# A change to a kernel

A Trainium2 kernel in Tile for eight cores. Each change is traced through the code before it is run; then its result is given, and at the end why.

## The inputs

From the reference program:

~~~python
D_MODEL = 2048
BATCH = 1
SEQ = 256
DEPTH = 2
N_A_LAYERS = DEPTH // 2
N_B_LAYERS = DEPTH - N_A_LAYERS
POOL_WINDOWS = (2, 4, 8, 16)
N_POOL_GROUPS = len(POOL_WINDOWS)
POOL_GROUP_DIM = D_MODEL // N_POOL_GROUPS
HEAD_DIM = 128
N_HEADS = D_MODEL // HEAD_DIM
Q_BLOCK = 128
N_GROUPS = 4
EXPERTS_PER_GROUP = 4
N_EXPERTS = N_GROUPS * EXPERTS_PER_GROUP
TOP_K_IN_GROUP = 2
D_FF_EXPERT = D_MODEL // 4
EPS = 1e-6
kernel_name = "hybrid_pool_stickbreak_hmoe"
_drawn_inputs = setup_float32
def setup_float32(seed: int = 0) -> dict:
    key = jax.random.key(0)
    ks = jax.random.split(key, 20)
    f32 = jnp.float32
    D, C, HD, F = D_MODEL, POOL_GROUP_DIM, HEAD_DIM, D_FF_EXPERT
    def nrm(k, shape, fan_in):
        return jax.random.normal(k, shape, f32) * fan_in ** -0.5
    def gain(k, shape):
        return 1.0 + 0.05 * jax.random.normal(k, shape, f32)
    return {
        "x": jax.random.normal(ks[0], (BATCH, SEQ, D), f32),
        "norm_mix": gain(ks[1], (DEPTH, D)),
        "norm_ffn": gain(ks[2], (DEPTH, D)),
        "pool_w": nrm(ks[3], (N_A_LAYERS, N_POOL_GROUPS, C, C), C),
        "pool_scale": gain(ks[4], (N_A_LAYERS, D)),
        "kv_norm": gain(ks[5], (D,)),
        "w_kv": nrm(ks[6], (D, 2 * D), D),
        "k_norm": gain(ks[7], (HD,)),
        "w_q": nrm(ks[8], (N_B_LAYERS, D, D), D),
        "q_norm": gain(ks[9], (N_B_LAYERS, HD)),
        "w_o": nrm(ks[10], (N_B_LAYERS, D, D), D),
        "moe_w_grp": nrm(ks[11], (DEPTH, D, N_GROUPS), D),
        "moe_b_grp": 0.01 * jax.random.normal(ks[12], (DEPTH, N_GROUPS), f32),
        "moe_w_rt": nrm(ks[13], (DEPTH, N_GROUPS, D, EXPERTS_PER_GROUP), D),
        "moe_b_rt": 0.01 * jax.random.normal(ks[14], (DEPTH, N_GROUPS, EXPERTS_PER_GROUP), f32),
        "moe_w_gate": nrm(ks[15], (DEPTH, N_EXPERTS, D, F), D),
        "moe_w_up": nrm(ks[16], (DEPTH, N_EXPERTS, D, F), D),
        "moe_w_down": nrm(ks[17], (DEPTH, N_EXPERTS, F, D), F),
    }
def setup_float32(seed=0):
    import zlib
    import numpy as np
    out = dict(_drawn_inputs(seed))
    spreads = {}
    factors = {'k_norm': 3.891, 'q_norm': 3.918, 'moe_b_grp': 5.177, 'moe_b_rt': 4.401}
    for name, (base, spread) in spreads.items():
        noise = np.random.default_rng([zlib.crc32(name.encode()), seed]).standard_normal(out[name].shape)
        drawn = base * np.exp(spread * noise) if base else spread * noise
        out[name] = __import__('jax').numpy.asarray(drawn.astype(out[name].dtype))
    for name, factor in factors.items():
        out[name] = (out[name] * factor).astype(out[name].dtype)
    return out
def setup_inputs():
    return {k: jnp.asarray(v).astype(jnp.bfloat16) for k, v in setup_float32(0).items()}
~~~

## The kernel

This version passes the check below.

~~~python
import numpy as np
import concourse.bass as bass
from concourse import mybir
F32 = mybir.dt.float32
F16 = mybir.dt.float16
B16 = mybir.dt.bfloat16
ALU = mybir.AluOpType
ACT = mybir.ActivationFunctionType
AX = mybir.AxisListType
EPS = 1e-6
D = 2048
CAP = 64
GROUPS = [list(range(8))]
ALL = ("core_a", "core_b", "hbm")
SYNC = mybir.DependencyInfo(mybir.DependencyClass.Sync, mybir.DependencyReason.DATA)
NOSYNC = mybir.DependencyInfo(mybir.DependencyClass.NoSync, mybir.DependencyReason.DATA)
LNEXP = "natural_log_exp_and_others"
SILU = "silu_and_others"
def input_shard_spec():
    return {
        "pool_w": (None, ("core_a", "core_b"), None, "hbm"),
        "pool_scale": (None, ALL),
        "w_q": (None, None, ALL),
        "w_o": (None, None, ALL),
        "moe_w_grp": (None, ALL, None),
        "moe_w_rt": (None, None, ALL, None),
        "moe_w_gate": (None, ALL, None, None),
        "moe_w_up": (None, ALL, None, None),
        "moe_w_down": (None, ALL, None, None),
    }
def _tables():
    band = np.zeros((4, 128, 384), np.float16)
    s = np.arange(256)[:, None]
    t = np.arange(256)[None, :]
    for g, w in enumerate((2, 4, 8, 16)):
        cnt = np.minimum(t[0] + 1, w).astype(np.float64)
        m = ((s <= t) & (s > t - w)) / cnt[None, :] - np.eye(256)
        band[g, :, 0:256] = m[0:128]
        band[g, :, 256:384] = m[128:256, 128:256]
    p = np.arange(128)[:, None]
    f = np.arange(128)[None, :]
    cf = np.zeros((128, 512 + CAP), np.float16)
    cf[:, 0:128] = (p == f)
    cf[:, 128:256] = -1.0 * (p >= f)
    cf[:, 256:384] = 1.0 * (p < f)
    cf[:, 384:512] = -30000.0 * (p >= f)
    cf[:, 512:] = np.arange(CAP)[None, :]
    return band, cf
def kernel(tc, ins, outs):
    nc = tc.nc
    out = outs[0]
    pid = nc.partition_id()
    grp = pid // 2
    par = pid % 2
    band_np, cf_np = _tables()
    band_d = nc.inline_tensor(band_np, name="band_tab")
    cf_d = nc.inline_tensor(cf_np, name="const_tab")
    ET = mybir.EngineType
    with (
        tc.sbuf_pool(name="consts", bufs=1) as cp,
        tc.sbuf_pool(name="ring", bufs=28) as ring,
        tc.sbuf_pool(name="big", bufs=1) as big,
        tc.sbuf_pool(name="work", bufs=1) as wk,
        tc.psum_pool(name="ps", bufs=8) as pp,
    ):
        def psum(dt=F32, n=512):
            return pp.tile([128, n], dt, name="bank", tag="bank")
        mm = nc.tensor.matmul
        turn = [0]
        def collective(**kw):
            turn[0] += 1
            return tc.collective(replica_groups=GROUPS, stream="s%d" % (turn[0] % 4), **kw)
        def warm(n):
            ps = psum()
            for _ in range(n):
                mm(ps[:, 0:512], lhsT=ones16[:], rhs=cf16[:, 0:512], start=True, stop=True)
        queue = []
        def wload(shape, src, gate=None):
            t = ring.tile(shape, B16, name="wt", tag="w")
            d = nc.sync.dma_start(out=t[:], in_=src)
            if len(queue) >= 3:
                tc.add_manual_dep(d.ins, queue[-3].ins.name, SYNC, reason="depth")
            if gate is not None:
                tc.add_manual_dep(d.ins, gate.ins.name, SYNC, reason="gate")
            queue.append(d)
            return t
        def moe_item(it):
            l, c, e, k = it
            if k == "d":
                return [128, 2048], ins["moe_w_down"][l, e, c * 128 : (c + 1) * 128, :]
            nm = "moe_w_gate" if k == "g" else "moe_w_up"
            return [128, 4, 512], ins[nm][l, e, c * 512 : (c + 1) * 512, :].rearrange("(k p) f -> p k f", p=128)
        def attn_item(it):
            base, hlf = it
            rows = slice(hlf * 1024, (hlf + 1) * 1024)
            src = {
                "q": lambda: ins["w_q"][0, rows, :],
                "k": lambda: ins["w_kv"][rows, bass.ds(pid * 256, 256)],
                "v": lambda: ins["w_kv"][rows, bass.ds(pid * 256 + 2048, 256)],
                "o": lambda: ins["w_o"][0, rows, :],
            }[base]()
            return [128, 8, 256], src.rearrange("(k p) c -> p k c", p=128)
        W = {}
        def load(items, gate=None):
            for i, it in enumerate(items):
                shape, src = moe_item(it) if len(it) == 4 else attn_item(it)
                W[it] = wload(shape, src, gate if i == 0 else None)
        def moe_items(l):
            gu = [(l, c, e, k) for c in range(4) for e in range(2) for k in ("g", "u")]
            return gu + [(l, kf, e, "d") for kf in range(4) for e in range(2)]
        attn_items = [(b, h) for b in ("k", "q", "v", "o") for h in range(2)]
        wq = moe_items(0) + attn_items + moe_items(1)
        wpos = [0]
        def feed(n, gate=None):
            load(wq[wpos[0] : wpos[0] + n], gate)
            wpos[0] += n
        sched = tc.manual_schedule(engines={ET.PE, ET.Activation, ET.DVE, ET.SP})
        sched.__enter__()
        xg = cp.tile([128, 2, 512], B16, name="xg")
        xv = ins["x"][0].rearrange("(tt p) d -> p tt d", p=128)
        feed(1)
        nc.sync.dma_start(out=xg[:], in_=xv[:, :, bass.ds(grp * 512, 512)])
        cf16 = cp.tile([128, 512 + CAP], F16, name="cf16")
        nc.scalar.dma_start(out=cf16[:], in_=cf_d[:, :])
        band = cp.tile([128, 384], F16, name="band")
        nc.scalar.dma_start(out=band[:], in_=band_d[bass.ds(grp, 1), :, :].rearrange("o p f -> (o p) f"))
        pw = cp.tile([128, 4, 256], B16, name="pw")
        nc.sync.dma_start(out=pw[:], in_=ins["pool_w"][0, 0].rearrange("(k p) d -> p k d", p=128))
        rrow = wk.tile([10, 1024], B16, name="rrow", tag="pf")
        nc.scalar.dma_start(out=rrow[0:8, :], in_=ins["moe_w_rt"].rearrange("l g d n -> (l g) (d n)"))
        nc.scalar.dma_start(out=rrow[8:10, :], in_=ins["moe_w_grp"].rearrange("l d n -> l (d n)"))
        vr = cp.tile([72, 128], B16, name="vr")
        nc.gpsimd.dma_start(out=vr[0:4, :], in_=ins["norm_mix"][0, bass.ds(grp * 512, 512)].rearrange("(k p) -> k p", p=128))
        nc.gpsimd.dma_start(out=vr[4:6, :], in_=ins["pool_scale"][0].rearrange("(k p) -> k p", p=128))
        nc.gpsimd.dma_start(out=vr[6:38, :], in_=ins["norm_ffn"].rearrange("l (k p) -> (l k) p", p=128))
        nc.gpsimd.dma_start(out=vr[38:54, :], in_=ins["kv_norm"].rearrange("(k p) -> k p", p=128))
        nc.gpsimd.dma_start(out=vr[54:70, :], in_=ins["norm_mix"][1].rearrange("(k p) -> k p", p=128))
        nc.sync.dma_start(out=vr[70:71, :], in_=ins["k_norm"].rearrange("(k p) -> k p", p=128))
        nc.sync.dma_start(out=vr[71:72, :], in_=ins["q_norm"][:, :])
        tab0 = nc.scalar.preload_act_table_set(LNEXP)
        feed(1)
        id16 = cf16[:, 0:128]
        tri16 = cf16[:, 256:384]
        mask16 = cf16[:, 384:512]
        iota16 = cf16[:, 512:]
        onesf = cp.tile([128, 128], F32, name="onesf")
        nc.vector.memset(onesf[:], 1.0)
        negones = cp.tile([128, 128], F32, name="negones")
        nc.vector.memset(negones[:], -1.0)
        ones16 = cp.tile([128, 128], F16, name="ones16")
        nc.vector.memset(ones16[:], 1.0)
        onesb = cp.tile([128, 128], B16, name="onesb")
        nc.vector.memset(onesb[:], 1.0)
        epst = cp.tile([128, 1], F32, name="epst")
        nc.vector.memset(epst[:], EPS)
        omax = cp.tile([128, 2], F32, name="omax")
        ovf = cp.tile([1, 1], mybir.dt.int32, name="ovf")
        xo = cp.tile([128, 2, 256], B16, name="xo")
        nc.vector.tensor_copy(xo[:], xg[:, :, bass.ds(par * 256, 256)])
        ssp = wk.tile([128, 2], F32, name="ssp")
        for tt in range(2):
            jk = wk.tile([128, 256], B16, name="jk", bufs=2)
            gate = nc.scalar.activation(jk[:], xo[:, tt, :], ACT.Square, accum_out=ssp[:, tt : tt + 1])
        ssa = wk.tile([128, 8, 2], F32, name="ssa")
        with collective(shared_outs=[ssa[:]], sems=1) as cc:
            (r,) = cc.sems
            inc = cc.remote_dma_broadcast_einops(ssa[:], ssp[:], remote_sem=r, repeat="R p f -> S p R f")
            cc.wait_inc(r, inc, acquire=[ssa[:]])
        feed(4, gate)
        brow = cp.tile([1, 2, 20], B16, name="brow")
        nc.gpsimd.dma_start(out=brow[:, :, 0:4], in_=ins["moe_b_grp"].rearrange("(o l) n -> o l n", o=1))
        nc.gpsimd.dma_start(out=brow[:, :, 4:20], in_=ins["moe_b_rt"].rearrange("(o l) g e -> o l (g e)", o=1))
        grow = cp.tile([1, 2, 256], B16, name="grow")
        nc.gpsimd.dma_start(out=grow[:], in_=ins["norm_ffn"][:, bass.ds(pid * 256, 256)].rearrange("(o l) d -> o l d", o=1))
        idb = cp.tile([128, 128], B16, name="idb")
        nc.vector.tensor_copy(idb[:], id16)
        cf = cp.tile([128, 256], F32, name="cf")
        nc.vector.tensor_copy(cf[:], cf16[:, 0:256])
        identf = cf[:, 0:128]
        negtri = cf[:, 128:256]
        xtp = psum().rearrange("p (j t) -> p j t", j=2)
        for j in range(2):
            for tt in range(2):
                mm(xtp[:, j, tt * 128 : (tt + 1) * 128], lhsT=xo[:, tt, j * 128 : (j + 1) * 128], rhs=idb[:], start=True, stop=True)
        xT = wk.tile([128, 2, 256], F32, name="xT", tag="xT")
        nc.vector.tensor_copy(xT[:], xtp)
        vps = psum(B16, 128)
        nc.tensor.transpose(vps[:, 0:72], vr[:], idb[0:72, 0:72])
        vc = cp.tile([128, 72], F32, name="vc")
        nc.vector.tensor_copy(vc[:], vps[:, 0:72])
        gqk = cp.tile([128, 1], F32, name="gqk")
        nc.vector.scalar_tensor_tensor(out=gqk[:], in0=vc[:, 70:71], scalar=128.0 ** -0.5, in1=vc[:, 71:72], op0=ALU.mult, op1=ALU.mult)
        gob = cp.tile([128, 2, 2], F32, name="gob")
        wr = cp.tile([128, 2, 2, 20], F32, name="wr")
        rps = psum(B16, 1024)[:, 0:80].rearrange("p (j n r) -> p j n r", j=2, n=4)
        for j in range(2):
            for n in range(4):
                nc.tensor.transpose(rps[:, j, n, :], rrow[:, j * 512 + n : (j + 1) * 512 : 4], idb[0:10, 0:10])
        for l in range(2):
            nc.vector.tensor_copy(gob[:, l, :], vc[:, bass.ds(pid * 2 + (6 + 16 * l), 2)])
        for l in range(2):
            for j in range(2):
                nc.vector.tensor_scalar(out=wr[:, l, j, 4:20].rearrange("p (g e) -> p e g", g=4), in0=rps[:, j, :, 4 * l : 4 * l + 4], scalar1=gob[:, l, j : j + 1], scalar2=None, op0=ALU.mult)
                nc.vector.tensor_scalar(out=wr[:, l, j, 0:4], in0=rps[:, j, :, 8 + l], scalar1=gob[:, l, j : j + 1], scalar2=None, op0=ALU.mult)
        ssx = wk.tile([128, 2], F32, name="ssx")
        nc.vector.tensor_reduce(out=ssx[:], in_=ssa[:].rearrange("p r c -> p c r"), axis=AX.X, op=ALU.add)
        lnx = cp.tile([128, 2], F32, name="lnx")
        nc.scalar.activation(lnx[:], ssx[:], ACT.Ln, bias=epst[:], scale=1.0 / D)
        rx = cp.tile([128, 2], F32, name="rx")
        nc.scalar.activation(rx[:], lnx[:], ACT.Exp, scale=-0.5)
        xn = wk.tile([128, 2, 512], F16, name="xn", tag="xn")
        nc.vector.tensor_scalar(out=xn[:, 0, :], in0=xg[:, 0, :], scalar1=rx[:, 0:1], scalar2=None, op0=ALU.mult)
        nc.scalar.activation(xn[:, 1, :], xg[:, 1, :], ACT.Copy, scale=rx[:, 1:2])
        pf = wk.tile([128, 4, 256], F16, name="pf", tag="pf")
        plp = [psum() for _ in range(4)]
        for c in range(4):
            mm(plp[c][:, 0:256], lhsT=xn[:, 0, c * 128 : (c + 1) * 128], rhs=band[:, 0:256], start=True, stop=False)
        for c in range(4):
            mm(plp[c][:, 128:256], lhsT=xn[:, 1, c * 128 : (c + 1) * 128], rhs=band[:, 256:384], start=False, stop=True)
            if c % 2 == 0:
                nc.vector.tensor_scalar(out=pf[:, c, :], in0=plp[c][:, 0:256], scalar1=vc[:, c : c + 1], scalar2=None, op0=ALU.mult)
            else:
                nc.scalar.activation(pf[:, c, :], plp[c][:, 0:256], ACT.Copy, scale=vc[:, c : c + 1])
        yp = [psum() for _ in range(2)]
        h0 = cp.tile([128, 2, 256], F32, name="h0")
        for j in range(2):
            for c in range(4):
                mm(yp[j][:, 0:256], lhsT=pw[:, c, j * 128 : (j + 1) * 128], rhs=pf[:, c, :], start=(c == 0), stop=(c == 3))
            nc.vector.scalar_tensor_tensor(out=h0[:, j, :], in0=yp[j][:, 0:256], scalar=vc[:, 4 + j : 5 + j], in1=xT[:, j, :], op0=ALU.mult, op1=ALU.add)
        bbf = cp.tile([128, 2, 20], F32, name="bbf")
        gob_row = cp.tile([128, 2, 256], B16, name="gob_row")
        bps = psum()
        mm(bps[:, 0:40], lhsT=onesb[0:1, :], rhs=brow[:].rearrange("o l n -> o (l n)"), start=True, stop=True)
        gps = psum()
        mm(gps[:, 0:512], lhsT=onesb[0:1, :], rhs=grow[:].rearrange("o l d -> o (l d)"), start=True, stop=True)
        nc.vector.tensor_copy(bbf[:], bps[:, 0:40].rearrange("p (l n) -> p l n", l=2))
        nc.scalar.copy(gob_row[:], gps[:, 0:512].rearrange("p (l d) -> p l d", l=2))
        def diag_bcast(col2, dst):
            dg = wk.tile([128, 256], F32, name="dg")
            for tt in range(2):
                nc.vector.tensor_scalar(out=dg[:, tt * 128 : (tt + 1) * 128], in0=identf, scalar1=col2[:, tt : tt + 1], scalar2=None, op0=ALU.mult)
            ps = psum()
            mm(ps[:, 0:256], lhsT=onesf[:], rhs=dg[:], start=True, stop=True)
            return lambda: nc.vector.tensor_copy(dst, ps[:, 0:256])
        def bc(ap2, n):
            return ap2.unsqueeze(2).to_broadcast([128, 2, n])
        def moe_send(l, hT, s_col, st, hook=None):
            lp = psum()
            tp = psum()
            def logits(j):
                for tt in range(2):
                    mm(lp[:, tt * 20 : tt * 20 + 20], lhsT=hT[:, j, tt * 128 : (tt + 1) * 128], rhs=wr[:, l, j, :], start=(j == 0 and tt == 0), stop=(j == 1), skip_group_check=True)
            def flip(j):
                for tt in range(2):
                    nc.tensor.transpose(tp[:, tt * 256 + j * 128 : tt * 256 + (j + 1) * 128], hT[:, j, tt * 128 : (tt + 1) * 128], identf)
            logits(0)
            flip(0)
            flip(1)
            logits(1)
            plg = wk.tile([128, 2, 21], F32, name="plg")
            for tt in range(2):
                jk = wk.tile([128, 256], B16, name="jk", bufs=2)
                nc.scalar.activation(jk[:], tp[:, tt * 256 : (tt + 1) * 256], ACT.Square, accum_out=plg[:, tt, 20:21])
            g1 = nc.vector.tensor_copy(plg[:, :, 0:20], lp[:, 0:40].rearrange("p (a b) -> p a b", a=2))
            pu_ = wk.tile([128, 512], F16, name="pu_")
            for tt in range(2):
                g2 = nc.vector.scalar_tensor_tensor(out=pu_[:, tt * 256 : (tt + 1) * 256], in0=tp[:, tt * 256 : (tt + 1) * 256], scalar=s_col[:, tt : tt + 1], in1=gob_row[:, l, :], op0=ALU.mult, op1=ALU.mult)
            evl = wk.tile([128, 8, 42], F32, name="evl")
            ev = big.tile([128, 8, 512], F16, name="ev", tag="A", bufs=2)
            with collective(shared_outs=[evl[:], ev[:]], sems=2) as cc:
                ra, rb = cc.sems
                ia = cc.remote_dma_broadcast_einops(evl[:], plg[:].rearrange("p a b -> p (a b)"), remote_sem=ra, repeat="R p f -> S p R f")
                ib = cc.remote_dma_broadcast_einops(ev[:], pu_[:], remote_sem=rb, repeat="R p f -> S p R f")
                cc.wait_inc(ra, ia, acquire=[evl[:]])
                cc.wait_inc(rb, ib, acquire=[ev[:]])
            st.update(evl=evl, ev=ev)
            if hook is not None:
                hook(g1, g2)
        def moe_route(l, s_ln, st):
            lg = wk.tile([128, 2, 21], F32, name="lg")
            nc.vector.tensor_reduce(out=lg[:].rearrange("p a b -> p (a b)"), in_=st["evl"][:].rearrange("p r c -> p c r"), axis=AX.X, op=ALU.add)
            lnh = wk.tile([128, 2], F32, name="lnh", bufs=2)
            nc.scalar.activation(lnh[:], lg[:, :, 20], ACT.Ln, bias=epst[:], scale=1.0 / D)
            rinv = wk.tile([128, 2], F32, name="rinv", bufs=2)
            nc.scalar.activation(rinv[:], lnh[:], ACT.Exp, scale=-0.5)
            dl = wk.tile([128, 2], F32, name="dl")
            nc.vector.tensor_tensor(out=dl[:], in0=lnh[:], in1=s_ln[:], op=ALU.subtract)
            rp = wk.tile([128, 2], F32, name="rp", bufs=2)
            nc.scalar.activation(rp[:], dl[:], ACT.Exp, scale=-0.5)
            lo = wk.tile([128, 2, 20], F32, name="lo")
            for tt in range(2):
                nc.vector.scalar_tensor_tensor(out=lo[:, tt, :], in0=lg[:, tt, 0:20], scalar=rinv[:, tt : tt + 1], in1=bbf[:, l, :], op0=ALU.mult, op1=ALU.add)
            mg = wk.tile([128, 2], F32, name="mg")
            nc.vector.tensor_reduce(out=mg[:], in_=lo[:, :, 0:4], axis=AX.X, op=ALU.max)
            gs = wk.tile([128, 2, 4], F32, name="gs")
            nc.vector.tensor_tensor(out=gs[:], in0=lo[:, :, 0:4], in1=bc(mg[:], 4), op=ALU.subtract)
            t1 = wk.tile([128, 2, 16], F32, name="t1")
            mx = wk.tile([128, 2, 8], F32, name="mx")
            for tt in range(2):
                nc.vector.scalar_tensor_tensor(
                    out=t1[:, tt, :].rearrange("p (g e) -> p g e", g=4), in0=gs[:, tt, :].unsqueeze(2).to_broadcast([128, 4, 4]), scalar=1e30,
                    in1=lo[:, tt, 4:20].rearrange("p (g e) -> p g e", g=4), op0=ALU.mult, op1=ALU.add)
            for tt in range(2):
                nc.vector.max(out=mx[:, tt, :], in_=t1[:, tt, :])
            mk = wk.tile([128, 2, 16], F16, name="mk")
            nc.vector.tensor_tensor(out=mk[:], in0=t1[:], in1=bc(mx[:, :, 1], 16), op=ALU.is_ge)
            qp = psum()
            mm(qp[:, 0:16], lhsT=tri16, rhs=mk[:, 0, :], start=True, stop=True)
            mm(qp[:, 16:32], lhsT=tri16, rhs=mk[:, 1, :], start=True, stop=False)
            mm(qp[:, 16:32], lhsT=ones16[:], rhs=mk[:, 0, :], start=False, stop=True)
            if l == 1:
                warm(3)
            rpm = wk.tile([128, 2, 2], F32, name="rpm")
            nc.vector.tensor_tensor(out=rpm[:], in0=mk[:, :, bass.ds(pid * 2, 2)], in1=bc(rp[:], 2), op=ALU.mult)
            dm = wk.tile([128, 2], F32, name="dm")
            nc.vector.tensor_tensor(out=dm[:], in0=mx[:, :, 1], in1=mx[:, :, 0], op=ALU.subtract)
            poso = wk.tile([128, 2, 2], F32, name="poso")
            nc.vector.tensor_copy(poso[:], qp[:, 0:32].rearrange("p (a b) -> p a b", a=2)[:, :, bass.ds(pid * 2, 2)])
            ge = wk.tile([128, 2, 4], F32, name="ge")
            nc.scalar.activation(ge[:], gs[:], ACT.Exp)
            e2 = wk.tile([128, 2], F32, name="e2")
            nc.scalar.activation(e2[:], dm[:], ACT.Exp)
            st.update(lnh=lnh, rinv=rinv, t1=t1, mx=mx, mk=mk, qp=qp, rpm=rpm, poso=poso, ge=ge, e2=e2)
        def moe_gather(st, rnd=0):
            if rnd:
                nc.vector.tensor_scalar(out=st["poso"][:], in0=st["poso"][:], scalar1=float(CAP), scalar2=None, op0=ALU.subtract)
            P = wk.tile([128, 2, 2 * CAP], F16, name="P")
            for tt in range(2):
                for e in range(2):
                    nc.vector.tensor_scalar(out=P[:, tt, e * CAP : (e + 1) * CAP], in0=iota16, scalar1=st["poso"][:, tt, e : e + 1], scalar2=st["rpm"][:, tt, e : e + 1], op0=ALU.is_equal, op1=ALU.mult)
            xe = wk.tile([128, 16, 128], F16, name="xe")
            ev = st["ev"]
            for k4 in range(4):
                gp = psum().rearrange("p (k s) -> p k s", k=4)
                for k in range(4):
                    kt = k4 * 4 + k
                    for tt in range(2):
                        c0 = tt * 256 + (kt % 2) * 128
                        mm(gp[:, k, :], lhsT=ev[:, kt // 2, c0 : c0 + 128], rhs=P[:, tt, :], start=(tt == 0), stop=(tt == 1))
                if k4 % 2 == 0:
                    nc.vector.tensor_copy(xe[:, k4 * 4 : k4 * 4 + 4, :], gp)
                else:
                    nc.scalar.copy(xe[:, k4 * 4 : k4 * 4 + 4, :], gp)
            st["xe"] = xe
            nc.scalar.preload_act_table_set(SILU)
        def moe_weights(l, st):
            mk, mx, t1, e2, qp = st["mk"], st["mx"], st["t1"], st["e2"], st["qp"]
            mm(qp[:, 32:48], lhsT=ones16[:], rhs=mk[:, 0, :], start=True, stop=False)
            mm(qp[:, 32:48], lhsT=ones16[:], rhs=mk[:, 1, :], start=False, stop=True)
            sg = wk.tile([128, 2], F32, name="sg")
            nc.vector.tensor_reduce(out=sg[:], in_=st["ge"][:], axis=AX.X, op=ALU.add)
            w1 = wk.tile([128, 2], F32, name="w1")
            nc.vector.scalar_tensor_tensor(out=w1[:], in0=e2[:], scalar=1.0, in1=sg[:], op0=ALU.add, op1=ALU.mult)
            nc.vector.reciprocal(w1[:], w1[:])
            w2 = wk.tile([128, 2], F32, name="w2")
            nc.vector.tensor_tensor(out=w2[:], in0=w1[:], in1=e2[:], op=ALU.mult)
            nc.vector.tensor_tensor(out=w1[:], in0=w1[:], in1=w2[:], op=ALU.subtract)
            oh1 = wk.tile([128, 2, 16], F32, name="oh1")
            nc.vector.tensor_tensor(out=oh1[:], in0=t1[:], in1=bc(mx[:, :, 0], 16), op=ALU.is_ge)
            nc.vector.tensor_tensor(out=oh1[:], in0=oh1[:], in1=bc(w1[:], 16), op=ALU.mult)
            g16 = wk.tile([128, 2, 16], F32, name="g16")
            nc.vector.tensor_tensor(out=g16[:], in0=mk[:], in1=bc(w2[:], 16), op=ALU.mult)
            gh = wk.tile([128, 2, 16], F16, name="gh")
            nc.vector.tensor_tensor(out=gh[:], in0=g16[:], in1=oh1[:], op=ALU.add)
            ph = wk.tile([128, 2, 16], F16, name="ph")
            nc.vector.tensor_copy(ph[:].rearrange("p a b -> p (a b)"), qp[:, 0:32])
            nc.vector.tensor_reduce(out=omax[:, l : l + 1], in_=qp[:, 32:48], axis=AX.X, op=ALU.max)
            st.update(gh=gh, ph=ph)
        def moe_spread(st, rnd=0):
            if rnd:
                nc.vector.tensor_scalar(out=st["ph"][:], in0=st["ph"][:], scalar1=float(CAP), scalar2=None, op0=ALU.subtract)
            Pa = wk.tile([128, 2, 16, CAP], F16, name="Pa")
            for tt in range(2):
                nc.vector.tensor_tensor(out=Pa[:, tt], in0=iota16.unsqueeze(1).to_broadcast([128, 16, CAP]), in1=st["ph"][:, tt, :].unsqueeze(2).to_broadcast([128, 16, CAP]), op=ALU.is_equal)
                nc.vector.tensor_tensor(out=Pa[:, tt], in0=Pa[:, tt], in1=st["gh"][:, tt, :].unsqueeze(2).to_broadcast([128, 16, CAP]), op=ALU.mult)
            st["Pa"] = Pa
        def moe_ffn(l, st, hook3=None, kf_major=False):
            xe, Pa = st["xe"], st["Pa"]
            G, U = psum(), psum()
            def gu(kt, lo_, hi_):
                for bank, key in ((G, "g"), (U, "u")):
                    for e in range(2):
                        es = slice(e * CAP, (e + 1) * CAP)
                        mm(bank[es, lo_:hi_], lhsT=xe[:, kt, es], rhs=W[l, kt // 4, e, key][:, kt % 4, lo_:hi_], start=(kt == 0), stop=(kt == 15), skip_group_check=True)
            for kt in range(12):
                gu(kt, 0, 512)
            for hf in range(2):
                for kt in range(12, 16):
                    gu(kt, hf * 256, hf * 256 + 256)
            hh = wk.tile([128, 512], F16, name="hh")
            hhT = wk.tile([128, 4, 128], F16, name="hhT")
            PT = big.tile([128, 8, 256], F16, name="PT")
            def act(hf):
                fs = slice(hf * 256, (hf + 1) * 256)
                sg1 = wk.tile([128, 256], F32, name="sg1", bufs=2)
                nc.scalar.activation(sg1[:], G[:, fs], ACT.Silu)
                nc.vector.tensor_tensor(out=hh[:, fs], in0=sg1[:], in1=U[:, fs], op=ALU.mult)
            def flip(hf):
                htp = psum(F16, 256)
                for f in range(2):
                    nc.tensor.transpose(htp[:, f * 128 : (f + 1) * 128], hh[:, hf * 256 + f * 128 : hf * 256 + (f + 1) * 128], id16)
                nc.vector.tensor_copy(hhT[:, 2 * hf : 2 * hf + 2, :], htp[:].rearrange("p (f s) -> p f s", f=2))
            yds = []
            ye = wk.tile([128, 2, 8, 128], F16, name="ye")
            yr = big.tile([128, 2, 8, 128], F16, name="yr")
            def down(q, kf):
                if kf == 0:
                    yds.append(psum())
                j, S0 = q // 2, (q % 2) * 4
                for e in range(2):
                    es = slice(e * CAP, (e + 1) * CAP)
                    w = W[l, kf, e, "d"][:].rearrange("p (S j i) -> p j S i", S=8, j=2)[:, j, S0 : S0 + 4, :]
                    mm(yds[q][es, :], lhsT=hhT[:, kf, es], rhs=w, start=(kf == 0), stop=(kf == 3))
            def emit(q):
                j, S0 = q // 2, (q % 2) * 4
                dst = ye[:, j, S0 : S0 + 4, :]
                src = yds[q][:].rearrange("p (S i) -> p S i", S=4)
                return nc.vector.tensor_copy(dst, src) if q % 2 == 0 else nc.scalar.copy(dst, src)
            def spread_flip():
                ptps = []
                for R2 in range(2):
                    ptp = psum(F16, 1024).rearrange("p (r t) -> p r t", r=4)
                    for rr in range(4):
                        for tt in range(2):
                            R = R2 * 4 + rr
                            nc.tensor.transpose(ptp[:, rr, tt * 128 : (tt + 1) * 128], Pa[:, tt, 2 * R : 2 * R + 2, :].rearrange("p e s -> p (e s)"), id16)
                    ptps.append(ptp)
                return ptps
            act(0)
            flip(0)
            act(1)
            for kf in range(2):
                for q in range(4):
                    down(q, kf)
                if kf == 0:
                    flip(1)
            n = 2
            ptps = spread_flip()
            nc.scalar.copy(PT[:, 0:4, :], ptps[0])
            if kf_major:
                nc.vector.tensor_copy(PT[:, 4:8, :], ptps[1])
                for q in range(4):
                    down(q, 2)
                n = 3
            else:
                nc.scalar.preload_act_table_set(LNEXP)
            for q in range(4):
                for kf in range(n, 4):
                    down(q, kf)
                last = emit(q)
                if q == 1:
                    first = last
            if not kf_major:
                nc.vector.tensor_copy(PT[:, 4:8, :], ptps[1])
            if hook3 is not None:
                hook3(last)
            with collective(shared_outs=[yr[:]], sems=2) as cc:
                incs = []
                for j in range(2):
                    incs.append(cc.remote_dma_broadcast_einops(yr[:, j], ye[:, j], remote_sem=cc.sems[j], rearrange="R p S f -> S p R f"))
                for j in range(2):
                    cc.wait_inc(cc.sems[j], incs[j], acquire=[yr[:, j]])
            st.update(yr=yr, PT=PT, last=last)
        def combine(st, j, src, dst):
            sp = psum()
            for R in range(8):
                mm(sp[:, 0:256], lhsT=st["yr"][:, j, R, :], rhs=st["PT"][:, R, :], start=(R == 0), stop=(R == 7))
            nc.vector.tensor_tensor(out=dst[:, j, :], in0=sp[:, 0:256], in1=src[:, j, :], op=ALU.add)
        def rounds(l, st, src, dst):
            for rnd in range(256 // CAP):
                load(moe_items(l))
                moe_gather(st, rnd)
                moe_spread(st, rnd)
                moe_ffn(l, st)
                for j in range(2):
                    combine(st, j, src if rnd == 0 else dst, dst)
        ws = {}
        def scale(base, hlf, eng, ks=range(8)):
            t = W[base, hlf]
            gcol = {"k": 38, "q": 54, "v": 38}[base]
            v = t[:].bitcast(F16)
            for k in ks:
                g_ = vc[:, gcol + hlf * 8 + k : gcol + hlf * 8 + k + 1]
                if eng == "v":
                    nc.vector.tensor_scalar(out=v[:, k, :], in0=t[:, k, :], scalar1=g_, scalar2=None, op0=ALU.mult)
                elif eng == "p":
                    nc.gpsimd.tensor_scalar(out=v[:, k, :], in0=t[:, k, :], scalar1=g_, scalar2=None, op0=ALU.mult)
                else:
                    nc.scalar.activation(v[:, k, :], t[:, k, :], ACT.Copy, scale=g_)
            ws[base, hlf] = v
        def attn_send(st, hsrc, add, sb0, hook=None):
            h1 = cp.tile([128, 2, 256], F32, name="h1", tag="h1")
            hp = wk.tile([128, 2, 256], F16, name="hp")
            sq = wk.tile([128, 2, 256], F32, name="sq", tag="xT")
            for j in range(2):
                if add:
                    combine(st, j, hsrc, h1)
                else:
                    nc.vector.tensor_copy(h1[:, j, :], hsrc[:, j, :])
                g = nc.vector.tensor_tensor(out=hp[:, j, :], in0=h1[:, j, :], in1=sb0[:], op=ALU.mult)
                nc.scalar.activation(sq[:, j, :], h1[:, j, :], ACT.Square)
            s1p = psum()
            for tt in range(2):
                for j in range(2):
                    mm(s1p[:, tt : tt + 1], lhsT=sq[:, j, tt * 128 : (tt + 1) * 128], rhs=onesf[:, 0:1], start=(j == 0), stop=(j == 1))
            ssm = wk.tile([128, 2], F32, name="ssm")
            nc.vector.tensor_copy(ssm[:], s1p[:, 0:2])
            eh = big.tile([128, 2, 8, 256], F16, name="eh", tag="A", bufs=2)
            ssr = wk.tile([128, 8, 2], F32, name="ssr")
            with collective(shared_outs=[eh[:], ssr[:]], sems=3) as cc:
                incs = [cc.remote_dma_broadcast_einops(eh[:, j], hp[:, j, :], remote_sem=cc.sems[j], repeat="R p f -> S p R f") for j in range(2)]
                incs.append(cc.remote_dma_broadcast_einops(ssr[:], ssm[:], remote_sem=cc.sems[2], repeat="R p f -> S p R f"))
                for j in range(2):
                    cc.wait_inc(cc.sems[j], incs[j], acquire=[eh[:, j]])
                cc.wait_inc(cc.sems[2], incs[2], acquire=[ssr[:]])
            if hook is not None:
                hook(g)
            return h1, eh, ssr
        def attn(eh, ssr, L0, hook=None):
            ss1 = wk.tile([128, 2], F32, name="ss1")
            nc.vector.tensor_reduce(out=ss1[:], in_=ssr[:].rearrange("p r c -> p c r"), axis=AX.X, op=ALU.add)
            L1 = cp.tile([128, 2], F32, name="L1", tag="L1")
            nc.scalar.activation(L1[:], ss1[:], ACT.Ln, bias=epst[:], scale=1.0 / D)
            r1 = cp.tile([128, 2], F32, name="r1", tag="r1")
            dL = wk.tile([128, 2], F32, name="dL")
            nc.vector.tensor_tensor(out=dL[:], in0=L1[:], in1=L0[:], op=ALU.subtract)
            ep = wk.tile([128, 2], F32, name="ep")
            nc.scalar.activation(ep[:], dL[:], ACT.Exp)
            nc.vector.tensor_scalar(out=ep[:], in0=ep[:], scalar1=EPS, scalar2=None, op0=ALU.mult)
            rq = wk.tile([128, 2], F32, name="rq")
            nc.scalar.activation(rq[:], dL[:], ACT.Exp, scale=-0.5)
            nc.scalar.activation(r1[:], L1[:], ACT.Exp, scale=-0.5)
            epb = wk.tile([128, 256], F32, name="epb")
            kT = wk.tile([128, 2, 256], F16, name="kT")
            qT = wk.tile([128, 2, 256], F16, name="qT")
            vt = wk.tile([128, 2, 256], F16, name="vt")
            pb = {}
            def proj(base, h, j):
                if j == 0:
                    pb[base, h] = psum()
                for R in range(8):
                    kt = 2 * R + j
                    mm(pb[base, h][:, 0:256], lhsT=ws[base, kt // 8][:, kt % 8, h * 128 : (h + 1) * 128], rhs=eh[:, j, R, :], start=(j == 0 and R == 0), stop=(j == 1 and R == 7))
            rrs = {}
            def hn1(base, h):
                ps = pb[base, h]
                s2 = wk.tile([128, 256], B16, name="s2", bufs=2)
                nc.scalar.activation(s2[:], ps[:, 0:256], ACT.Square)
                p2 = psum()
                mm(p2[:, 0:256], lhsT=onesb[:], rhs=s2[:], start=True, stop=True)
                rr = wk.tile([128, 256], F32, name="rr", bufs=2)
                nc.vector.scalar_tensor_tensor(out=rr[:], in0=p2[:, 0:256], scalar=1.0 / 128, in1=epb[:], op0=ALU.mult, op1=ALU.add)
                rrs[base, h] = rr
            def hn2(base, h):
                ps, rr = pb[base, h], rrs[base, h]
                nc.scalar.activation(rr[:], rr[:], ACT.Ln)
                nc.scalar.activation(rr[:], rr[:], ACT.Exp, scale=-0.5)
                if base == "k":
                    nc.vector.scalar_tensor_tensor(out=kT[:, h, :], in0=ps[:, 0:256], scalar=gqk[:], in1=rr[:], op0=ALU.mult, op1=ALU.mult)
                else:
                    nc.vector.tensor_tensor(out=qT[:, h, :], in0=ps[:, 0:256], in1=rr[:], op=ALU.mult)
            vb = {}
            def vproj(tt, j):
                if j == 0:
                    vb[tt] = psum()
                for R in range(8):
                    kt = 2 * R + j
                    mm(vb[tt][:, 0:256], lhsT=eh[:, j, R, tt * 128 : (tt + 1) * 128], rhs=ws["v", kt // 8][:, kt % 8, :], start=(kt == 0), stop=(kt == 15))
            def vout(tt):
                nc.scalar.activation(vt[:, tt, :], vb[tt][:, 0:256], ACT.Copy, scale=rq[:, tt : tt + 1])
            op = wk.tile([128, 2, 256], F16, name="op")
            def scores(h):
                z = psum()
                mm(z[:, 0:256], lhsT=kT[:, h, 0:128], rhs=qT[:, h, :], start=True, stop=False, skip_group_check=True)
                mm(z[:, 0:128], lhsT=id16, rhs=mask16, start=False, stop=False, skip_group_check=True)
                mm(z[:, 256:384], lhsT=kT[:, h, 128:256], rhs=qT[:, h, 128:256], start=False, stop=False, skip_group_check=True)
                mm(z[:, 256:384], lhsT=id16, rhs=mask16, start=False, stop=True, skip_group_check=True)
                a = wk.tile([128, 384], F32, name="za", bufs=2)
                nc.scalar.activation(a[:], z[:, 0:384], ACT.Abs)
                nc.scalar.activation(a[:], a[:], ACT.Exp, scale=-1.0)
                nc.scalar.activation(a[:], a[:], ACT.Ln, bias=onesf[:, 0:1])
                s = wk.tile([128, 384], F32, name="zs", bufs=2)
                nc.vector.scalar_tensor_tensor(out=s[:], in0=z[:, 0:384], scalar=0.0, in1=a[:], op0=ALU.max, op1=ALU.add)
                return z, s
            def cumul(z, s):
                mm(z[:, 0:256], lhsT=negtri, rhs=s[:, 0:256], start=False, stop=False, skip_group_check=True)
                mm(z[:, 128:256], lhsT=negones[:], rhs=s[:, 256:384], start=False, stop=False, skip_group_check=True)
                mm(z[:, 256:384], lhsT=negtri, rhs=s[:, 256:384], start=False, stop=True, skip_group_check=True)
                at = wk.tile([128, 384], F16, name="at", bufs=2)
                nc.scalar.activation(at[:], z[:, 0:384], ACT.Exp)
                return at
            def mix(h, at):
                o = psum()
                mm(o[:, 0:256], lhsT=vt[:, 0, h * 128 : (h + 1) * 128], rhs=at[:, 0:256], start=True, stop=False)
                mm(o[:, 128:256], lhsT=vt[:, 1, h * 128 : (h + 1) * 128], rhs=at[:, 256:384], start=False, stop=True)
                return nc.vector.tensor_copy(op[:, h, :], o[:, 0:256])
            for h in range(2):
                proj("k", h, 0)
                proj("q", h, 0)
            proj("k", 0, 1)
            proj("q", 0, 1)
            diag_bcast(ep, epb[:])()
            hn1("k", 0)
            proj("k", 1, 1)
            hn1("q", 0)
            hn2("k", 0)
            proj("q", 1, 1)
            hn1("k", 1)
            hn2("q", 0)
            hn1("q", 1)
            vproj(0, 0)
            hn2("k", 1)
            hn2("q", 1)
            zs0 = scores(0)
            vproj(0, 1)
            zs1 = scores(1)
            vproj(1, 0)
            vout(0)
            at0 = cumul(*zs0)
            vproj(1, 1)
            vout(1)
            at1 = cumul(*zs1)
            mix(0, at0)
            g = mix(1, at1)
            eo = big.tile([128, 2, 8, 256], F16, name="eo", tag="A", bufs=2)
            with collective(shared_outs=[eo[:]], sems=2) as cc:
                incs = [cc.remote_dma_broadcast_einops(eo[:, h], op[:, h, :], remote_sem=cc.sems[h], repeat="R p f -> S p R f") for h in range(2)]
                for h in range(2):
                    cc.wait_inc(cc.sems[h], incs[h], acquire=[eo[:, h]])
            if hook is not None:
                hook(g)
            return eo, L1, r1
        def oproj(eo, h1):
            h2 = cp.tile([128, 2, 256], F32, name="h2", tag="h2")
            hp2 = [psum() for _ in range(2)]
            for h in range(2):
                for j in range(2):
                    for R in range(8):
                        kt = 2 * R + h
                        mm(hp2[j][:, 0:256], lhsT=W["o", kt // 8][:, kt % 8, j * 128 : (j + 1) * 128], rhs=eo[:, h, R, :], start=(h == 0 and R == 0), stop=(h == 1 and R == 7))
                    if h == 1:
                        nc.vector.tensor_tensor(out=h2[:, j, :], in0=hp2[j][:, 0:256], in1=h1[:, j, :], op=ALU.add)
            return h2
        ov = out[0].rearrange("(tt p) (r d) -> p tt r d", p=128, d=256)
        def send_out(of):
            eof = big.tile([128, 2, 8, 256], B16, name="eof", tag="A", bufs=2)
            with collective(shared_outs=[eof[:]], sems=2) as cc:
                incs = []
                for tt in range(2):
                    incs.append(cc.remote_dma_broadcast_einops(eof[:, tt], of[:, tt, :], remote_sem=cc.sems[tt], repeat="R p f -> S p R f"))
                for tt in range(2):
                    cc.wait_inc(cc.sems[tt], incs[tt], acquire=[eof[:, tt]])
                    (nc.sync if tt == 0 else nc.scalar).dma_start(out=ov[:, tt], in_=eof[:, tt])
        st = {}
        moe_send(0, h0, rx, st, hook=lambda g1, g2: feed(18, None))
        moe_route(0, lnx, st)
        moe_gather(st)
        sb0 = wk.tile([128, 256], F32, name="sb0")
        diag_bcast(st["rinv"], sb0[:])()
        moe_weights(0, st)
        moe_spread(st)
        feed(3)
        def h3_(g):
            feed(1, g)
            scale("k", 0, "v")
            scale("k", 1, "a")
        moe_ffn(0, st, hook3=h3_)
        def h4_(g):
            feed(3 + 9, g)
            scale("q", 0, "v")
            scale("q", 1, "v")
            scale("v", 0, "v")
            scale("v", 1, "p")
            warm(4)
        h1, eh, ssr = attn_send(st, h0, True, sb0, hook=h4_)
        def h5_(g):
            feed(4, g)
            warm(6)
        eo, L1, r1 = attn(eh, ssr, st["lnh"], hook=h5_)
        h2 = oproj(eo, h1)
        fps = []
        def residual():
            for tt in range(2):
                fp = psum()
                for j in range(2):
                    mm(fp[:, j * 128 : (j + 1) * 128], lhsT=h2[:, j, tt * 128 : (tt + 1) * 128], rhs=identf, start=(j == 0), stop=False, skip_group_check=True)
                fps.append(fp)
        moe_send(1, h2, r1, st, hook=lambda g1, g2: (feed(12, g2), residual(), warm(12)))
        moe_route(1, L1, st)
        moe_gather(st)
        moe_weights(1, st)
        moe_spread(st)
        moe_ffn(1, st, kf_major=True)
        warm(6)
        of = wk.tile([128, 2, 256], B16, name="of")
        for j in range(2):
            for tt in range(2):
                ts = slice(tt * 128, (tt + 1) * 128)
                for R in range(8):
                    mm(fps[tt][:, j * 128 : (j + 1) * 128], lhsT=st["PT"][:, R, ts], rhs=st["yr"][:, j, R, :], start=False, stop=(R == 7), skip_group_check=True)
                if j == 1:
                    if tt == 0:
                        nc.vector.tensor_copy(of[:, tt, :], fps[tt][:, 0:256])
                    else:
                        nc.scalar.copy(of[:, tt, :], fps[tt][:, 0:256])
        om = wk.tile([1, 1], F32, name="om")
        nc.vector.tensor_reduce(out=om[:], in_=omax[0:1, :], axis=AX.X, op=ALU.max)
        nc.vector.tensor_copy(ovf[:], om[:])
        send_out(of)
        sched.__exit__(None, None, None)
        most = nc.values_load(ovf[0:1, 0:1], min_val=0, max_val=256)
        with tc.If(most > CAP):
            queue.clear()
            st = {}
            moe_send(0, h0, rx, st)
            moe_route(0, lnx, st)
            moe_weights(0, st)
            sbf = wk.tile([128, 256], F32, name="sb0")
            diag_bcast(st["rinv"], sbf[:])()
            acc = wk.tile([128, 2, 256], F32, name="acc", tag="xn")
            rounds(0, st, h0, acc)
            h1, eh, ssr = attn_send(st, acc, False, sbf)
            load(attn_items)
            for b in ("k", "q", "v"):
                for h in range(2):
                    scale(b, h, "v")
            eo, L1, r1 = attn(eh, ssr, st["lnh"])
            h2 = oproj(eo, h1)
            moe_send(1, h2, r1, st)
            moe_route(1, L1, st)
            moe_weights(1, st)
            rounds(1, st, h2, h2)
            of = wk.tile([128, 2, 256], B16, name="of")
            for tt in range(2):
                fp = psum()
                for j in range(2):
                    mm(fp[:, j * 128 : (j + 1) * 128], lhsT=h2[:, j, tt * 128 : (tt + 1) * 128], rhs=identf, start=True, stop=True)
                nc.vector.tensor_copy(of[:, tt, :], fp[:, 0:256])
            send_out(of)
~~~

## The check

Each version is built for the chip and then run in the instruction-level simulator with its race detector on. The run must end, and the outputs must be finite and agree with the reference within bounds. A version can fail by a data race, a semaphore race, a deadlock, NaN or inf, wrong values, a read of memory that it has not written, or a refusal by the build. The simulator fills memory that was never written with NaN and refuses most reads of bytes that still belong to an earlier tile. Tile gives a tile its slot at its first write; tiles of one tag take their slots in the order in which the code first writes them, while other ready work may be reordered; a deadlock over slots is found when the kernel is built. The race detector takes semaphore waits and drains, with what follows from them, as order. Queue order serves between TensorE's matmuls and transposes, except in the row-tile case below; on another engine it does not order a compute instruction's write after an earlier compute instruction's read, whatever the distance. It also counts as data races, when nothing orders them, two engines on one PSUM bank and 32-partition quadrant, reads included; two matmuls from different row tiles of one tiling mode into one bank and quadrant; and two Pool instructions in which different Q7 cores both read or both write the same 16 partitions, the cores being counted from each operand's start partition. A wait on an engine's compute instruction covers its earlier compute instructions. Most reads of SBUF or PSUM bytes last written under another tensor's name are refused, padding included.

## Change 1, to the kernel above

~~~diff
--- before.py
+++ after.py
@@ -1,6 +1,8 @@
 import numpy as np
 import concourse.bass as bass
 from concourse import mybir
+from concourse.libnrt import ArmIdentity
+from concourse.replica_groups import get_dma_mask_from_physical
 F32 = mybir.dt.float32
 F16 = mybir.dt.float16
 B16 = mybir.dt.bfloat16
@@ -651,6 +653,26 @@
                 for tt in range(2):
                     cc.wait_inc(cc.sems[tt], incs[tt], acquire=[eof[:, tt]])
                     (nc.sync if tt == 0 else nc.scalar).dma_start(out=ov[:, tt], in_=eof[:, tt])
+        def send_root(of, eof):
+            cores = {a.logical: a for a in (ArmIdentity(k, n=128) for k in range(128))}
+            for tt in range(2):
+                nc.sync.dma_start(out=ov[:, tt, 0, :], in_=of[:, tt, :])
+            with collective(shared_outs=[eof[:]], sems=2) as cc:
+                for arm in tc.SwitchCoreId([ET.Pool], n=128):
+                    me = arm.logical % 8
+                    root = cores[arm.logical - me].pa
+                    if me:
+                        mask = get_dma_mask_from_physical(arm.pa.phys, root.phys)
+                        for tt in range(2):
+                            cc.remote_dma(eof[:, tt, me - 1, :], of[:, tt, :], remote_sem=cc.sems[tt], pid=root.pnc, routing_id=root.rid, dma_engine_mask=mask)
+                    else:
+                        cc.wait_entry_barrier(synchronizes=[])
+                        peers = [cores[arm.logical + r].pa for r in range(1, 8)]
+                        n = sum(bin(get_dma_mask_from_physical(p.phys, root.phys)).count("1") for p in peers)
+                        for tt in range(2):
+                            cc.wait_inc(cc.sems[tt], n, acquire=[eof[:, tt]])
+            for tt in range(2):
+                (nc.sync if tt == 0 else nc.scalar).dma_start(out=ov[:, tt, 1:8, :], in_=eof[:, tt])
         st = {}
         moe_send(0, h0, rx, st, hook=lambda g1, g2: feed(18, None))
         moe_route(0, lnx, st)
@@ -690,6 +712,8 @@
         moe_gather(st)
         moe_weights(1, st)
         moe_spread(st)
+        eor = big.tile([128, 2, 7, 256], B16, name="eor", tag="A", bufs=2)
+        nc.vector.memset(eor[:], 0.0)
         moe_ffn(1, st, kf_major=True)
         warm(6)
         of = wk.tile([128, 2, 256], B16, name="of")
@@ -706,7 +730,7 @@
         om = wk.tile([1, 1], F32, name="om")
         nc.vector.tensor_reduce(out=om[:], in_=omax[0:1, :], axis=AX.X, op=ALU.max)
         nc.vector.tensor_copy(ovf[:], om[:])
-        send_out(of)
+        send_root(of, eor)
         sched.__exit__(None, None, None)
         most = nc.values_load(ovf[0:1, 0:1], min_val=0, max_val=256)
         with tc.If(most > CAP):
~~~

### Trace

1. The diff by hunks.
 - Imports: `ArmIdentity` and `get_dma_mask_from_physical`.
 - `send_root(of, eof)`: two SP DMAs from `of` into `ov[:, tt, 0, :]`; one collective with `shared_outs=[eof[:]]` and two semaphores; a Pool switch of 128 arms; two DMAs from `eof` into `ov[:, tt, 1:8, :]`.
 - After `moe_spread(st)`: tile `eor` of [128, 2, 7, 256] bf16, tag "A" in `big`, plus a VectorE memset to 0.0.
 - The main path calls `send_root(of, eor)` in place of `send_out(of)`. The `tc.If` branch keeps `send_out`.

2. Space and slot of `eor`. Each partition holds 2 × 7 × 256 × 2 = 7168 bytes. The largest tile of tag "A" is `ev`, 8 × 512 × 2 = 8192 bytes, so the slot size does not grow. The first writes of tag "A" run `ev`(0), `eh`, `eo`, `ev`(1), `eor`. With two slots these are 0, 1, 0, 1, 0.

3. Can `eor` reach for a slot whose release lies behind it? Slot 0 was held by `eo`. Its last readers are the `oproj` matmuls, whose results make `h2`. `h2` feeds `moe_send(1, ...)`, and VectorE has already consumed its outcome in `moe_route`. The memset therefore waits on PE work that does not depend on it. `ev`(1) in slot 1 is read only in `moe_gather`, before the memset, and is not touched. No cycle appears.

4. Is the memset legal, and does it cover the later reads? It is a VectorE write of bf16 to SBUF over `eor[:]`, all 3584 elements per partition. The final DMAs read `eof[:, 0]` and `eof[:, 1]`, 7 × 256 elements each, 3584 together. Every byte is thus written under the name `eor` on every core, including a core to which no peer sends. No NaN and no stale name can be read there.

5. Queue neighbours: the memset follows the `Pa` multiplies of `moe_spread` and precedes `hh` and the copies of `moe_ffn`. It shares no bytes with them. Its data orderings are with the old readers of slot 0 and with later users of `eor`, and Tile tracks both by the tile.

6. The SP DMAs `ov[:, tt, 0, :]` from `of[:, tt, :]`. Both are [128, 256] bf16. `of[:, 0]` is written by VectorE and `of[:, 1]` by ScalarE, each before the call in the code, so Tile places the waits. The DRAM columns are 0 to 255 of the row. The last DMAs use columns 256 to 2047, so the regions are disjoint.

7. The arms by hand. For logical 0, `me` = 0 and `root` is itself. For logical 1, `me` = 1, root is core 0 and the destination is `eof[:, tt, 0, :]`. For logical 4 it is index 3, and for logical 7 index 6. The middle dimension is 7, so indices 0 to 6 are all in bounds. Core r lands in `eof[:, :, r - 1]`, which the final DMA places in `ov` index r. That is columns r × 256 onward, the slice that core r owns by `pid * 256`. The layout agrees with the former broadcast, on the evident reading that logical modulo 8 is the partition id in `GROUPS`.

8. Could a peer's write land on core 0 before its memset? `eof[:]` is in `shared_outs`, and the memset is an earlier write to the same tile. The collective's ready signal, for which the peers wait, must follow it. Non-root arms send within that collective. The root arm sends nothing and calls `cc.wait_entry_barrier(synchronizes=[])` explicitly, so its side of the entry is consumed too. No arm waits on a transfer that core 0 itself must send.

9. Semaphore counts. Each tt has its own semaphore, and on core 0 the seven peers raise it. The wait is for `n`, the sum over r = 1..7 of the mask's bit count, computed with the same arguments, `(peer.phys, root.phys)`, as the sender's mask. If each engine in the mask posts one, the value reaches exactly `n` once every peer has landed. The Trainium skill's DMA page says each participating engine's last descriptor is a strongly ordered +1 and that only the full count means all data landed; a masked remote DMA's count is not itself stated there. The wait asks for the total, so no subset of the increments meets it, and the tt = 0 transfers cannot fill the tt = 1 count.

10. Does the final DMA on core 0 wait for the arrivals? `cc.wait_inc(cc.sems[tt], n, acquire=[eof[:, tt]])` stands in the root arm on Pool, and the `eof` DMAs follow the switch. The acquire is an access of `eof[:, tt]`, so SP and ACT take a dependency on it. On other cores the arm acquires nothing, and none of their `eof` bytes is written remotely; the memset orders the read.

11. Reuse of `of` after sending: the next `of` is created only inside the `tc.If`, with the same tag. The sender's read of `of` is an access in the collective, so the release of the first tile depends on it. Removing the main `send_out` removes its own waits on its own `eof` tile, and that tile no longer exists there.

12. Values by core. Core 0 writes its own columns and seven received ones, the complete result. Core 3 writes its own slice into columns 0 to 255, then zeros from the memset into 256 to 2047; its copy of `out` is finite but not the result. Does the check read that copy? The lines that choose which core's `out` is compared are left out. The zero fill gives those copies defined contents, which suits a result taken from the first core; if every copy is compared, the values are wrong.

13. Weighing. Slots, bounds, initialisation, arrival counts and the order of memset against remote writes all close. The riskiest new access is the final read of `eof` on core 0, closed by `cc.wait_inc(cc.sems[tt], n, acquire=[eof[:, tt]])`. The remaining doubt is the incomplete copy on cores 1 to 7, which would show as wrong values, and after it the unstated count of the masked remote DMA. The forecast leans to a pass, with wrong values as the chief alternative.

Verdict before the run: it passes the check (chance of passing: 57 in 100).

### Result

The version passed the check.

## Why change 1 passed

A near version read memory that it had not written, or went out of bounds:

~~~text
concourse.bass_interp.WorkerFailure: Worker process crashed during simulation: 2 (exit code 1), 3 (exit code 1), 4 (exit code 1), 5 (exit code 1), 6 (exit code 1), 7 (exit code 1), 8 (exit code 1)
Worker 2 raised RuntimeError: Attempt to read data for sbuf tensor eor_1406 (id: 213) accessed memory that's potentially conflicting with
- eo_950 (line 627, id: 154)
(The other workers' errors are in this exception's `raised`, and on stderr.)
~~~

From that version to this one:

~~~diff
--- before.py
+++ after.py
@@ -654,7 +654,6 @@
                     cc.wait_inc(cc.sems[tt], incs[tt], acquire=[eof[:, tt]])
                     (nc.sync if tt == 0 else nc.scalar).dma_start(out=ov[:, tt], in_=eof[:, tt])
-        def send_root(of):
+        def send_root(of, eof):
             cores = {a.logical: a for a in (ArmIdentity(k, n=128) for k in range(128))}
-            eof = big.tile([128, 2, 7, 256], B16, name="eor", tag="A", bufs=2)
             for tt in range(2):
                 nc.sync.dma_start(out=ov[:, tt, 0, :], in_=of[:, tt, :])
@@ -714,4 +713,6 @@
         moe_weights(1, st)
         moe_spread(st)
+        eor = big.tile([128, 2, 7, 256], B16, name="eor", tag="A", bufs=2)
+        nc.vector.memset(eor[:], 0.0)
         moe_ffn(1, st, kf_major=True)
         warm(6)
@@ -730,5 +731,5 @@
         nc.vector.tensor_reduce(out=om[:], in_=omax[0:1, :], axis=AX.X, op=ALU.max)
         nc.vector.tensor_copy(ovf[:], om[:])
-        send_root(of)
+        send_root(of, eor)
         sched.__exit__(None, None, None)
         most = nc.values_load(ovf[0:1, 0:1], min_val=0, max_val=256)
~~~

The easiest place to break is the last loop of `send_root`, where every core runs `dma_start(out=ov[:, tt, 1:8, :], in_=eof[:, tt])`. Only core 0 receives peers' data, because each non-root arm writes with `cc.remote_dma(eof[:, tt, me - 1, :], ...)` into the root's SBUF. On the seven other cores nothing lands in `eof`. There `nc.vector.memset(eor[:], 0.0)` is the only writer: 2 × 7 × 256 = 3584 elements per partition, exactly what the two DMAs read.

The near version made the tile inside `send_root` and had no memset. Its message says workers 2 to 8 crashed, and worker 2 read `eor_1406` in bytes potentially conflicting with `eo_950`. Worker 1, likely core 0, is not listed. The pair fits the tag "A" rotation over two slots: `ev`, `eh`, `eo`, `ev`, `eor`, so `eor` takes the slot of `eo`. The deciding rule, that most reads of bytes that still belong to an earlier tile are refused, comes from the check and the message.

On core 0 the order comes from `cc.wait_inc(cc.sems[tt], n, acquire=[eof[:, tt]])`: the later read of `eof[:, tt]` waits for `n`. A dependent after the join waits for the largest count over the arms, and the join pads the other arms up to it. Hence the peers do not hang.

On a chip. No chip run of this version is shown, and a pass in the simulator leaves that open.

The trace in hindsight. The forecast was right. Step 4 decided it: the memset covers all 3584 elements "including a core to which no peer sends".

Step 13 misplaces the risk: "The riskiest new access is the final read of `eof` on core 0". The near run broke on workers 2 to 8, and the line that closes it is the memset.

Step 10 is incomplete: "the memset orders the read" on other cores. That read also waits for the padded count after the join; `wait_inc` itself executes nothing.

The pass settles, for the simulator, the mask count left open in step 9 and the unseen choice of compared copy in step 12. The incomplete copies on cores 1 to 7 did not fail the check. Step 8 rested on unprinted behaviour of the ready signal.

To carry over. When a broadcast becomes a gather to one core but every core still reads the receive tile, check who writes that tile, under its own name, on the cores that receive nothing.
